# A change to a kernel

A Trainium2 kernel in raw Bass. Each change is traced through the code before it is run; then its result is given, and at the end why.

## The inputs

From the reference program:

~~~python
D_MODEL = 1024
BATCH = 1
SEQ = 1024
DEPTH = 1
ATTN_HEAD_DIM = 64
ATTN_WIDTH = D_MODEL // 2
ATTN_HEADS = ATTN_WIDTH // ATTN_HEAD_DIM
HGRN_EXPAND = 128
HGRN_WIDTH = D_MODEL - ATTN_WIDTH
HGRN_HEADS = HGRN_WIDTH // HGRN_EXPAND
HGRN_HEAD_V = HGRN_WIDTH // HGRN_HEADS
IN_SPLITS = (ATTN_WIDTH, ATTN_WIDTH, ATTN_WIDTH, ATTN_HEADS,
             HGRN_WIDTH, HGRN_WIDTH, HGRN_WIDTH, HGRN_WIDTH)
IN_PROJ_WIDTH = 3 * ATTN_WIDTH + ATTN_HEADS + 4 * HGRN_WIDTH
Q_BLOCK = 128
HGRN_CHUNK = 64
N_GROUPS = 4
EXPERTS_PER_GROUP = 4
N_EXPERTS = N_GROUPS * EXPERTS_PER_GROUP
TOP_K_IN_GROUP = 2
D_EXPERT = D_MODEL // 2
NORM_EPS = 1e-6
kernel_name = "hybrid_fox_hgrn2_hmoe_adaln_layer"
_drawn_inputs = setup_inputs
def setup_inputs(seed: int = 0) -> dict:
    key = jax.random.key(seed)
    ks = jax.random.split(key, 21)
    f32 = jnp.float32
    def nrm(k, shape, s):
        return jax.random.normal(k, shape, f32) * s
    return {
        "x": nrm(ks[0], (BATCH, SEQ, D_MODEL), 1.0),
        "c": nrm(ks[1], (BATCH, D_MODEL), 1.0),
        "w_ada": nrm(ks[2], (DEPTH, D_MODEL, 6 * D_MODEL), D_MODEL ** -0.5),
        "b_ada": nrm(ks[3], (DEPTH, 6 * D_MODEL), 0.02),
        "norm1_g": 1.0 + nrm(ks[4], (DEPTH, D_MODEL), 0.02),
        "w_in": nrm(ks[5], (DEPTH, D_MODEL, IN_PROJ_WIDTH), D_MODEL ** -0.5),
        "b_fox": 1.0 + nrm(ks[6], (DEPTH, ATTN_HEADS), 0.1),
        "q_norm_g": 1.0 + nrm(ks[7], (DEPTH, ATTN_HEAD_DIM), 0.02),
        "k_norm_g": 1.0 + nrm(ks[8], (DEPTH, ATTN_HEAD_DIM), 0.02),
        "attn_out_g": 1.0 + nrm(ks[9], (DEPTH, ATTN_WIDTH), 0.02),
        "hgrn_lb": nrm(ks[10], (DEPTH + 1, HGRN_WIDTH), 1.0),
        "hgrn_out_g": 1.0 + nrm(ks[11], (DEPTH, HGRN_WIDTH), 0.02),
        "w_out": nrm(ks[12], (DEPTH, D_MODEL, D_MODEL), D_MODEL ** -0.5),
        "norm2_g": 1.0 + nrm(ks[13], (DEPTH, D_MODEL), 0.02),
        "w_router_group": nrm(ks[14], (DEPTH, D_MODEL, N_GROUPS), D_MODEL ** -0.5),
        "b_router_group": nrm(ks[15], (DEPTH, N_GROUPS), 0.01),
        "w_router_expert": nrm(ks[16], (DEPTH, D_MODEL, N_EXPERTS), D_MODEL ** -0.5),
        "b_router_expert": nrm(ks[17], (DEPTH, N_EXPERTS), 0.01),
        "w_gate": nrm(ks[18], (DEPTH, N_EXPERTS, D_MODEL, D_EXPERT), D_MODEL ** -0.5),
        "w_up": nrm(ks[19], (DEPTH, N_EXPERTS, D_MODEL, D_EXPERT), D_MODEL ** -0.5),
        "w_down": nrm(ks[20], (DEPTH, N_EXPERTS, D_EXPERT, D_MODEL), D_EXPERT ** -0.5),
    }
def setup_inputs(seed=0):
    import zlib
    import numpy as np
    out = dict(_drawn_inputs(seed))
    spreads = {}
    factors = {'norm1_g': 3.594,
     'q_norm_g': 8.0,
     'k_norm_g': 7.905,
     'attn_out_g': 34.152,
     'hgrn_out_g': 16.491,
     'b_router_group': 64.0,
     'b_router_expert': 64.0,
     'b_fox': 2.854,
     'norm2_g': 8.0}
    for name, (base, spread) in spreads.items():
        noise = np.random.default_rng([zlib.crc32(name.encode()), seed]).standard_normal(out[name].shape)
        drawn = base * np.exp(spread * noise) if base else spread * noise
        out[name] = jnp.asarray(drawn.astype(out[name].dtype))
    for name, factor in factors.items():
        out[name] = (out[name] * factor).astype(out[name].dtype)
    return out
~~~

## The kernel

This version passes the check below. Parts that the changes do not touch are left out, as marked.

~~~python
from contextlib import ExitStack
import concourse.bass as bass
from concourse import mybir
P = 128
D = 1024
KD = D // P
SEQ = 1024
NT = SEQ // P
HALF = 512
AH, DH = 8, 64
AW = AH * DH
AUG = DH + 2
# ... lines 13 to 18 left out
F = 512
KF = F // P
# ... lines 21 to 39 left out
    def did(self, ins):
        ins.then_inc(self.sem, 1)
        self.n += 1
    def done(self):
        self.eng.wait_ge(self.sem, self.base + self.n)
    def then(self, ins):
        self.did(ins)
        self.done()
# ... lines 48 to 54 left out
def one(ap, keep=0):
    if len(ap.shape) == 3 + keep:
        return ap.rearrange("p a c t -> p (a c) t" if keep else "p a t -> p (a t)")
    return ap
def over(ap, axis, shape):
    return ap.unsqueeze(axis).broadcast_to(shape)
def build(nc, a):
    with ExitStack() as kernel_memory:
        def keep(name, shape, dt=F32):
            return kernel_memory.enter_context(nc.sbuf_tensor(name, shape, dt))
        PASSED[:] = [kernel_memory.enter_context(nc.semaphore("passed"))]
        ps = kernel_memory.enter_context(nc.psum_tensor("ps", [P, 8, HALF], F32))
        c = {
# ... lines 68 to 75 left out
            "ncum": keep("ncum", [P, NT, AH]),
# ... lines 77 to 81 left out
        with ExitStack() as m:
            for n in ("ao", "ho"):
                c[n] = m.enter_context(nc.sbuf_tensor(n, [P, NT, AW], F32))
            with ExitStack() as mh:
# ... lines 86 to 88 left out
                c["wq"] = mh.enter_context(nc.sbuf_tensor("wq", [P, KD, 3, DH], F32))
                with ExitStack() as mw:
                    cols = mw.enter_context(nc.sbuf_tensor("cols", [P, KD * (4 * DK + AH)], F32))
                    c["wt"] = cols[:, 0:2 * KD * DK].rearrange("p (k a n) -> p k a n", k=KD, a=2)
                    c["wv"] = cols[:, 2 * KD * DK:].rearrange("p (k n) -> p k n", k=KD)
                    c["raw"] = cols[:, 0:2 * NT * 3 * DH].rearrange("p (a t n) -> p a t n", a=2, t=NT)
# ... lines 95 to 107 left out
def load_attention_head(sp, a, c, h):
    w_in = a["w_in"][0].rearrange("(k p) n -> p k n", p=P)
    for n, col in enumerate((C_AQ, C_AK, C_AV)):
        sp.dma_start(c["wq"][:, :, n], w_in[:, :, ds(h * DH + col, DH)]).then_inc(c["s_wq"], 16)
def project(pe, c, ps, i, bank):
    for k in range(KD):
        last = pe.matmul(ps[:, bank, 0:3 * DH], c["hT"][:, k, i * P:(i + 1) * P],
                         c["wq"][:, k].rearrange("p a d -> p (a d)"), start=(k == 0), stop=(k == KD - 1))
    last.then_inc(c["s_apj"], 1)
def normalise(nc, a, c, ps):
    with ExitStack() as m:
        def sb(name, shape, dt=F32):
            return m.enter_context(nc.sbuf_tensor(name, shape, dt))
# ... lines 121 to 129 left out
        ss, rs = sb("ss", [P, NT]), sb("rs", [P, NT])
# ... lines 131 to 135 left out
        s_cexp, s_v, s_sq, s_rt, s_h, s_tr, s_ev0, s_ev1 = (
# ... lines 137 to 142 left out
        with nc.Block() as block:
# ... lines 144 to 173 left out
            def _(act):
# ... lines 175 to 181 left out
                for i in range(NT):
# ... lines 183 to 185 left out
                    act.activation(sq[:, :], xt[:, i], ACT.Square, accum_out=ss[:, i:i + 1]).then_inc(s_sq, 1)
                    act.wait_ge(s_sq, i + 1)
                    act.activation(rs[:, i:i + 1], ss[:, i:i + 1], ACT.Sqrt, scale=1.0 / D,
                                   bias=c["eps"][:, :]).then_inc(s_rt, 1)
# ... lines 190 to 200 left out
            def _(dve):
# ... lines 202 to 204 left out
                v.then(dve.reciprocal(cexp[:, :], cexp[:, :]))
                v.then(dve.tensor_tensor(c["scol"][:, :], cexp[:, :], ccol[:, :], ALU.mult))
                dve.tensor_copy(csil[:, :, :], over(c["scol"][:, :], 2, [P, KD, P])).then_inc(s_csil, 1)
# ... lines 208 to 214 left out
                for i in range(NT):
                    dve.wait_ge(s_rt, i + 1)
                    v.then(dve.reciprocal(rs[:, i:i + 1], rs[:, i:i + 1]))
# ... lines 218 to 251 left out
            def _(pe):
                def product(n):
                    r = order[n]
                    pe.wait_ge(s_w[r], 16)
                    if n >= 2:
                        pe.wait_ge(s_rc, n - 1)
                    for k in range(KD):
                        last = pe.matmul(ps[:, n % 2], csil[:, k], wada[:, n % 3, k], start=(k == 0), stop=(k == KD - 1))
                    last.then_inc(s_row, 1)
# ... lines 261 to 270 left out
                for i in range(NT):
# ... lines 272 to 279 left out
                    for n in range(2):
                        if i == ADA_AT[n]:
                            product(n)
# ... lines 283 to 287 left out
                product(2)
                product(3)
# ... lines 290 to 292 left out
def hgrn(nc, a, c, ps):
    with ExitStack() as m:
        def sb(name, shape, dt=F32):
            return m.enter_context(nc.sbuf_tensor(name, shape, dt))
# ... lines 297 to 317 left out
        ss, rs = sb("hss", [P, NT]), sb("hrs", [P, NT])
        s_wt, s_wv, s_k = c["s_wt"], c["s_wv"], sem("h_k")
# ... lines 320 to 327 left out
        s_sub, s_raw, s_ss, s_rt = sem("h_sub"), sem("h_raw"), sem("h_ss"), sem("h_rt")
# ... lines 329 to 331 left out
        with nc.Block() as block:
            @block.sync
            def _(sp):
                sp.dma_start(lbx[:, :, :], a["hgrn_lb"].rearrange("l (h p) -> p l h", p=P),
                             allow_slow_non_contiguous=True).then_inc(s_k, 16)
                sp.dma_start(gout[:, :], a["hgrn_out_g"][0].partition_broadcast(P)).then_inc(s_k, 16)
                sp.dma_start(wv[:, :, 2 * DK:], w_in[:, :, C_AF:C_AF + AH]).then_inc(s_k, 16)
                load_attention_head(sp, a, c, 0)
                with sp.Fori(1, GH) as h:
# ... lines 341 to 352 left out
            def _(act):
                act.wait_ge(s_k, 48)
                act.wait_ge(s_sub, 1)
                act.activation(lbw[:, :, :], lbw[:, :, :], ACT.Exp).then_inc(s_a, 1)
                def copy_out(u, h, par):
# ... lines 358 to 369 left out
                    else:
                        act.copy(xv[:, par, u - 4], bank[:, 0:2 * DK]).then_inc(s_e, 1)
                        if isinstance(h, int):
# ... lines 373 to 385 left out
                def head(h, more):
                    nxt = (h + 1) % 2
                    def units(*us):
                        for u in us:
                            if more:
                                copy_out(u, h + 1, nxt)
                            elif u < NT:
                                act.wait_ge(c["s_apj"], u + 1)
                                act.copy(c["raw"][:, 0, u], ps[:, 6 + u % 2, 0:3 * DH]).then_inc(c["s_acp"], 1)
# ... lines 395 to 398 left out
                    for l in range(2, LEVELS):
                        factor(l, h)
                        units(*COPY_AFTER[l])
                        if l == 4 and more:
                            log_f(h + 1)
                    if more:
# ... lines 405 to 413 left out
                    act.activation(rs[:, :], ss[:, :], ACT.Sqrt, scale=1.0 / DK, bias=c["eps"][:, :]).then_inc(s_rt, 1)
# ... lines 415 to 420 left out
                with act.Fori(0, GH - 1) as h:
# ... lines 422 to 424 left out
            def _(dve):
                dve.wait_ge(s_k, 48)
                v = Steps(dve, s_v)
                v.then(dve.tensor_tensor(lb[:, :], lbx[:, 0], lbx[:, 1], ALU.max))
                dve.tensor_tensor(lbw[:, :, :], lbx[:, :, :], over(lb[:, :], 1, [P, 2, GH]),
# ... lines 430 to 432 left out
                v.then(dve.reciprocal(oml[:, :], oml[:, :]))
# ... lines 434 to 438 left out
                v.then(dve.tensor_tensor(tf[:, :], tf[:, :], c["before"][:, :], ALU.mult))
# ... lines 440 to 445 left out
                def sigmoid_f(h):
# ... lines 447 to 449 left out
                    v.did(dve.reciprocal(u, u))
                def gates(h):
# ... lines 452 to 455 left out
                    v.then_alone(dve.reciprocal(k, k))
# ... lines 457 to 487 left out
                def take_scores(l, h):
                    wait_alone(dve, s_g, h * (LEVELS + 1) + l + 2)
                    for b in range(2):
                        v.did(dve.copy_predicated(
                            sc[:, 4 * b:4 * b + 4], over(masks[:, l], 1, [P, 4, P]),
# ... lines 493 to 500 left out
                def output_gate(h):
# ... lines 502 to 505 left out
                    v.then_alone(dve.reciprocal(g, g))
                    v.then(dve.tensor_tensor(g, g, hg[:, :, DK:], ALU.mult))
                    v.then(dve.tensor_tensor(g, g, over(gout[:, ds(h * DK, DK)], 1, [P, NT, DK]), ALU.mult))
                def output(h):
                    g = one(ug[:, h % 2], 1)
                    dve.wait_ge(s_os, 2 * h + 2)
                    dve.tensor_reduce(ss[:, :], sc[:, :, :], X, ALU.add).then_inc(s_ss, 1)
                    dve.wait_ge(s_rt, h + 1)
                    v.then(dve.reciprocal(rs[:, :], rs[:, :]))
                    v.then(dve.tensor_tensor(g, g, over(rs[:, :], 2, [P, NT, DK]), ALU.mult))
# ... lines 516 to 522 left out
                def head(h, more):
# ... lines 524 to 528 left out
                    for b in range(2):
                        v.did(dve.tensor_tensor(sc[:, 4 * b:4 * b + 4], ps[:, GR[0] + b].rearrange("p (c t) -> p c t", t=P),
                                                over(c["ident"][:, :], 1, [P, 4, P]), ALU.mult))
# ... lines 532 to 546 left out
                    if more:
# ... lines 548 to 551 left out
                    if more:
# ... lines 553 to 559 left out
                    if more:
# ... lines 561 to 563 left out
                    if more:
# ... lines 565 to 568 left out
                    assert v.n == V_STEPS or not more, v.n
# ... lines 570 to 579 left out
                with dve.Fori(0, GH - 1) as h:
# ... lines 581 to 583 left out
            def _(pe):
                def unit(u, h, ahead):
# ... lines 586 to 588 left out
                    if u == 4:
                        pe.wait_ge(s_wv, h * 32 + 32 * ahead + 32)
                        if not ahead:
                            pe.wait_ge(s_k, 48)
# ... lines 593 to 620 left out
                def head(h, more):
                    def units(*us):
                        for u in us:
                            if more:
# ... lines 625 to 663 left out
                with pe.Fori(0, GH - 1) as h:
# ... lines 665 to 670 left out
def attention(nc, a, c, ps):
    with ExitStack() as m:
        def sb(name, shape, dt=F32):
            return m.enter_context(nc.sbuf_tensor(name, shape, dt))
# ... lines 675 to 677 left out
        raw = c["raw"]
        sqr = sb("sqr", [P, NT, 2 * DH])
        qk = sb("qk", [P, NT, 2, AUG])
# ... lines 681 to 683 left out
        o = sb("o", [P, NT, DH])
        osq = sb("osq", [P, NT, DH])
        nm, rsum = sb("nm", [P, NT]), sb("rsum", [P, NT])
        rin, oss = sb("rin", [P, NT]), sb("oss", [P, NT])
        ss = sb("ass", [P, NT, 2])
        gqk = sb("gqk", [P, 2, DH])
# ... lines 690 to 694 left out
        s_k, s_w, s_ada_w = sem("a_k"), c["s_wq"], sem("a_adaw")
        s_pj, s_cp = c["s_apj"], c["s_acp"]
# ... lines 697 to 699 left out
        s_acc, s_ada, s_adae, s_v, s_pool = (sem(f"a_{n}") for n in ("acc", "ada", "adae", "v", "pool"))
# ... lines 701 to 705 left out
        s_rt, s_oss, s_ort = sem("a_rt"), sem("a_oss"), sem("a_ort")
# ... lines 707 to 710 left out
        first = [sum(len(x) for x in groups[:qi]) for qi in range(NT)]
# ... lines 712 to 720 left out
        with nc.Block() as block:
            @block.sync
            def _(sp):
                sp.dma_start(bfox[:, :], a["b_fox"][0].partition_broadcast(P)).then_inc(s_k, 16)
                sp.dma_start(gqk[:, 0], a["q_norm_g"][0].partition_broadcast(P)).then_inc(s_k, 16)
                sp.dma_start(gqk[:, 1], a["k_norm_g"][0].partition_broadcast(P)).then_inc(s_k, 16)
                sp.dma_start(gatt[:, :], a["attn_out_g"][0].partition_broadcast(P)).then_inc(s_k, 16)
# ... lines 728 to 731 left out
                with sp.Fori(1, AH) as h:
# ... lines 733 to 739 left out
            def _(pool):
                pool.memset(blank[:, :], 0.0).then_inc(s_blank, 1)
                pool.wait_ge(s_blank, 1)
                with pool.Fori(MINT, MAXT) as t:
                    pool.dma_start(a["y_dram"][ds(t * P, P), :], blank[:, :]).then_inc(s_bl, 16)
                v = Steps(pool, s_pool)
                def half(h):
# ... lines 747 to 749 left out
                    v.then(pool.tensor_tensor(wada[:, :, :], wada[:, :, :],
                                              over(c["scol"][:, :], 2, [P, KD, HALF]), ALU.mult))
# ... lines 752 to 756 left out
                with pool.Fori(0, AH) as h:
# ... lines 758 to 760 left out
            def _(act):
                def copy_out(i, h, par):
# ... lines 763 to 766 left out
                    act.copy(raw[:, par, i], ps[:, 7, 0:3 * DH]).then_inc(s_cp, 1)
                def square(i, h, par):
                    wait_alone(act, s_cp, h * NT + i + 1)
                    for n in range(2):
                        cols = slice(n * DH, (n + 1) * DH)
                        act.activation(sqr[:, i, cols], one(raw[:, par], 1)[:, i, cols], ACT.Square,
                                       accum_out=ss[:, i, n:n + 1]).then_inc(s_pje, 1)
# ... lines 774 to 776 left out
                def qk_root(h):
                    act.wait_ge(s_pje, h * 2 * NT + 2 * NT)
                    act.activation(ss[:, :, :], ss[:, :, :], ACT.Sqrt, scale=1.0 / DH, bias=c["eps"][:, :]).then_inc(s_rt, 1)
                def out_root(h):
                    act.wait_ge(s_oss, h + 1)
                    act.activation(oss[:, :], oss[:, :], ACT.Sqrt, scale=1.0 / DH, bias=c["eps"][:, :]).then_inc(s_ort, 1)
                def head(h, prev, more):
                    for i in range(NT):
                        act.wait_ge(s_nm, h * NT + i + 1)
                        act.wait_ge(s_t, h * NG + (first[i - 1] if i >= 2 else 0) + 1)
                        act.activation(p[:, i % 2, 0:(i + 1) * P], scores(i)[:, 0:(i + 1) * P], ACT.Exp,
                                       bias=nm[:, i:i + 1], accum_out=rsum[:, i:i + 1]).then_inc(s_p, 1)
                        if more:
# ... lines 790 to 793 left out
                        for n, (g, size) in enumerate(groups[i]):
                            q = first[i] + n
                            if q % 2 == 0:
                                copy_group(act, act.copy, q, size, h, s_te0)
                        if more:
                            for j in PROJECT[i][1:]:
                                copy_out(j, h + 1, (h + 1) % 2)
                            for j in PROJECT[i]:
                                square(j, h + 1, (h + 1) % 2)
                            if i == 4:
                                qk_root(h + 1)
                        if prev and i == 3:
# ... lines 806 to 818 stand in the diff
                with act.Fori(1, AH - 1) as h:
                    head(h, True, True)
                head(AH - 1, True, False)
                out_root(AH - 1)
            @block.vector
# ... lines 824 to 832 stand in the diff
                v.then(dve.tensor_tensor(lf[:, :, :], mn[:, :, :], ab[:, :, :], ALU.subtract))
                for i in range(1, NT):
                    v.then(dve.tensor_tensor(pre[:, i], pre[:, i - 1], lf[:, i - 1], ALU.add))
                dve.nop().then_inc(s_cum, 1)
                dve.wait_ge(s_cs, 1)
                cm = ps[:, 5, 0:NT * AH].rearrange("p (t h) -> p t h", h=AH)
                v.did(dve.tensor_copy(c["cum"][:, :, :], cm))
# ... lines 840 to 855 stand in the diff
                    v.done()
                    v.then(dve.tensor_tensor(qk[:, :, 1, 0:DH], qk[:, :, 1, 0:DH],
                                             over(gqk[:, 1], 1, [P, NT, DH]), ALU.mult))
                    dve.nop().then_inc(s_norm, 1)
                def k_out(h):
                    for b in range(2):
                        dve.wait_ge(s_kt, 2 * h + b + 1)
                        dve.tensor_copy(kT[:, b * HALF:(b + 1) * HALF], ps[0:AUG, b]).then_inc(s_kT, 1)
                def divide(h):
                    dve.wait_ge(s_pv, h * NT + NT + 1)
                    v.then(dve.tensor_tensor(o[:, :, :], ps[:, 6].rearrange("p (t d) -> p t d", d=DH),
                                             over(rin[:, :], 2, [P, NT, DH]), ALU.mult))
# ... lines 868 to 872 left out
                def out_norm(h):
                    dve.wait_ge(s_ort, h + 1)
                    v.then(dve.reciprocal(oss[:, :], oss[:, :]))
                    v.then(dve.tensor_tensor(o[:, :, :], o[:, :, :], over(oss[:, :], 2, [P, NT, DH]), ALU.mult))
                    v.did(dve.tensor_tensor(c["ao"][:, :, ds(h * DH, DH)], o[:, :, :],
                                            over(gatt[:, ds(h * DH, DH)], 1, [P, NT, DH]), ALU.mult))
                def odd_groups(i, h):
                    for n, (g, size) in enumerate(groups[i]):
                        q = first[i] + n
                        if q % 2:
                            copy_group(dve, dve.tensor_copy, q, size, h, s_te1)
                def head(h, prev, more):
                    for i in range(NT):
                        dve.wait_ge(s_s, h * NT + i + 1)
                        d = scores(i)[:, i * P:(i + 1) * P]
# ... lines 888 to 894 stand in the diff
                            odd_groups(i - 1, h)
                        if prev:
                            for at, part in enumerate((divide, out_squares, out_sums, None, out_norm)):
                                if part and at == i:
                                    part(h - 1)
                        if more and i == 5:
                            norm_a(h + 1)
                        if more and i == 6:
                            norm_b(h + 1)
                    if more:
                        k_out(h + 1)
# ... lines 906 to 912 stand in the diff
                before_heads = v.n
                with dve.Fori(1, AH - 1) as h:
                    v.base, v.n = before_heads - A_STEPS + h * A_STEPS, 0
                    head(h, True, True)
                    assert v.n == A_STEPS, v.n
                v.base, v.n = before_heads + (AH - 2) * A_STEPS, 0
                head(AH - 1, True, False)
                for part in (divide, out_squares, out_sums, out_norm):
                    part(AH - 1)
            @block.tensor
            def _(pe):
# ... lines 924 to 932 left out
                def turn(i, h):
                    pe.wait_ge(s_p, h * NT + i + 2)
                    for n, (g, size) in enumerate(groups[i]):
                        q = first[i] + n
# ... lines 937 to 943 left out
                def values(i, h):
                    if i == 0:
                        pe.wait_ge(s_o1, h + 1)
                    v = raw[:, h % 2]
                    if len(v.shape) == 4:
                        v = v.rearrange("p a t n -> p (a t) n")
                    last_q = first[i] + len(groups[i]) - 1
# ... lines 951 to 953 left out
                    for kb in range(i + 1):
                        q = first[i] + kb // 4
                        last = pe.matmul(ps[:, 6, i * DH:(i + 1) * DH], pT[:, q % 4, kb % 4],
                                         v[:, kb, 2 * DH:3 * DH], start=(kb == 0), stop=(kb == i))
                    last.then_inc(s_pv, 1)
                def ada(h):
                    pe.wait_ge(s_acc, h + 1)
                    pe.matmul(ps[:, 7], c["ones"][:, :], acc[:, :], start=True, stop=True).then_inc(s_ada, 1)
                def turn_k(h):
                    for b in range(2):
                        for i in range(4):
                            last = pe.transpose(ps[0:AUG, b, i * P:(i + 1) * P], qk[:, 4 * b + i, 1], c["ident"][:, :])
                        last.then_inc(s_kt, 1)
                def turn_q(b, h):
                    for i in range(4):
                        last = pe.transpose(ps[0:AUG, (7, 0)[b], i * P:(i + 1) * P], qk[:, 4 * b + i, 0], c["ident"][:, :])
                    last.then_inc(s_qt, 1)
# ... lines 971 to 984 stand in the diff
                        if more:
                            for j in PROJECT[i][:1]:
                                project_next(j, h)
                        if 0 < i < NT - 1:
                            score(i + 1, h)
                        if more and i == NT - 1:
# ... lines 991 to 997 stand in the diff
                            for j in PROJECT[i][1:]:
                                project_next(j, h)
                            if i == NT - 1:
                                pe.wait_ge(s_kT, 2 * h + 3)
# ... lines 1002 to 1007 stand in the diff
                          start=True, stop=False)
                pe.matmul(ps[:, 5, 0:NT * AH], c["ones"][:, :], pre[:, :, :].rearrange("p t h -> p (t h)"),
                          start=False, stop=True).then_inc(s_cs, 1)
                pe.wait_ge(s_norm, 1)
                turn_k(0)
                turn_q(0, 0)
                pe.wait_ge(s_kT, 1)
                turn_q(1, 0)
                head(0, True)
                with pe.Fori(1, AH - 1) as h:
# ... lines 1018 to 1021 left out
def project_out(nc, a, c, ps):
    with ExitStack() as m:
        def sb(name, shape, dt=F32):
            return m.enter_context(nc.sbuf_tensor(name, shape, dt))
# ... lines 1026 to 1035 left out
        ss, rs = sb("oss2", [P, 1]), sb("ors", [P, 1])
        s_k, s_x, s_cat, s_ct, s_cte, s_mm = (sem(f"o_{n}") for n in ("k", "x", "cat", "ct", "cte", "mm"))
        s_x1, s_sq, s_h2, s_st, s_ht, s_hte, s_r, s_re, s_v, s_y = (
            sem(f"o_{n}") for n in ("x1", "sq", "h2", "st", "ht", "hte", "r", "re", "v", "y"))
        s_rt, s_wh, s_wl, s_ctl = (sem(f"o_{n}") for n in ("rt", "wh", "wl", "ctl"))
        x3 = a["x"].rearrange("b s d -> (b s) d")
        with nc.Block() as block:
            @block.sync
            def _(sp):
                sp.dma_start(wr[:, :, 0:G], a["w_router_group"][0].rearrange("(k p) n -> p k n", p=P)).then_inc(s_k, 16)
                sp.dma_start(wr[:, :, G:NR], a["w_router_expert"][0].rearrange("(k p) n -> p k n", p=P)).then_inc(s_k, 16)
                sp.dma_start(g2[:, :], a["norm2_g"][0].partition_broadcast(P)).then_inc(s_k, 16)
                sp.dma_start(c["brt"][:, 0:G], a["b_router_group"][0].partition_broadcast(P)).then_inc(s_k, 16)
                sp.dma_start(c["brt"][:, G:NR], a["b_router_expert"][0].partition_broadcast(P)).then_inc(s_k, 16)
# ... lines 1050 to 1054 left out
                with sp.Fori(1, NT) as i:
# ... lines 1056 to 1061 left out
            def _(pool):
# ... lines 1063 to 1066 left out
                with pool.Fori(1, NT) as i:
# ... lines 1068 to 1071 left out
            def _(act):
                def cat_out(i):
                    for b in range(2):
                        act.wait_ge(s_ct, 2 * i + b + 1)
                        if not (isinstance(i, int) and i == 0):
# ... lines 1077 to 1083 left out
                def square(i):
                    act.wait_ge(s_x1, i + 1)
                    act.activation(sq[:, :], x1[:, :], ACT.Square, accum_out=ss[:, :]).then_inc(s_sq, 1)
                    act.wait_ge(s_sq, i + 1)
                    act.activation(rs[:, :], ss[:, :], ACT.Sqrt, scale=1.0 / D, bias=c["eps"][:, :]).then_inc(s_rt, 1)
# ... lines 1089 to 1093 left out
                square(0)
                with act.Fori(1, NT - 1) as i:
                    cat_out(i + 1)
                    h_out(i - 1)
                    square(i)
                h_out(NT - 2)
                square(NT - 1)
                h_out(NT - 1)
            @block.vector
            def _(dve):
                v = Steps(dve, s_v)
                dve.wait_ge(s_k, 80)
                v.then(dve.scalar_tensor_tensor(g2[:, :], c["mod"][:, 2], 1.0, g2[:, :], ALU.add, ALU.mult))
                start = v.n
                def cat_rest(i):
                    for b in range(2):
                        dve.wait_ge(s_cte, 2 * i + b + 1)
                        half = slice(4 * b, 4 * b + 4)
                        dve.tensor_tensor(cat_low[:, half].rearrange("p k t -> p (k t)"), ps[:, b],
                                          cat_high[:, half].rearrange("p k t -> p (k t)").bitcast(F32),
                                          ALU.subtract).then_inc(s_ctl, 1)
                def logits(i):
# ... lines 1116 to 1122 stand in the diff
                    dve.wait_ge(s_x, 16 * i + 16)
                    if not first:
                        dve.wait_ge(s_st, 32 * i)
                    for b in range(2):
                        dve.wait_ge(s_mm, 2 * i + b + 1)
                        cols = slice(b * HALF, (b + 1) * HALF)
                        v.did(dve.tensor_tensor(x1[:, cols], ps[:, 2 + b], c["mod"][:, 0, cols], ALU.mult))
# ... lines 1130 to 1137 stand in the diff
                        dve.wait_ge(s_ht, 2 * i)
                    v.then(dve.scalar_tensor_tensor(h2[:, :], x1[:, :], rs[:, :], g2[:, :], ALU.mult, ALU.mult))
                    dve.tensor_tensor(h2[:, :], h2[:, :], c["mod"][:, 1], ALU.add).then_inc(s_h2, 1)
                cat_rest(0)
# ... lines 1142 to 1151 stand in the diff
                def turn_cat(i):
                    pe.wait_ge(s_cat, 2 * i + 2)
                    for b in range(2):
                        if not (isinstance(i, int) and i == 0):
                            pe.wait_ge(s_ctl, 2 * i - 1 + b)
                        for k in range(4):
                            last = pe.transpose(ps[:, b, k * P:(k + 1) * P],
                                                cat[:, (4 * b + k) * P:(4 * b + k + 1) * P], c["ident"][:, :])
                        last.then_inc(s_ct, 1)
                def product(i):
                    pe.wait_ge(s_ctl, 2 * i + 2)
                    first = isinstance(i, int) and i == 0
                    if not first:
                        pe.wait_ge(s_y, i)
                    for k in range(KD):
                        if first:
                            pe.wait_ge(s_wl, k + 1)
                        for b in range(2):
                            cols = slice(b * HALF, (b + 1) * HALF)
                            pe.matmul(ps[:, 2 + b], cat_high[:, k], wo_high[:, k, cols], start=(k == 0), stop=False)
                            pe.matmul(ps[:, 2 + b], cat_high[:, k], wo_low[:, k, cols], start=False, stop=False)
                            last = pe.matmul(ps[:, 2 + b], cat_low[:, k], wo_high[:, k, cols], start=False,
# ... lines 1174 to 1180 stand in the diff
                        for k in range(4):
# ... lines 1182 to 1187 stand in the diff
                        last = pe.matmul(ps[:, 6, 0:NR], h2T[:, k], wr[:, k], start=(k == 0), stop=(k == KD - 1))
                    last.then_inc(s_r, 1)
                for s, n in ((s_hte, 2), (s_re, 1), (s_r, 1)):
# ... lines 1191 to 1205 stand in the diff
def experts(nc, a, c, ps):
    with ExitStack() as m:
        def sb(name, shape, dt=F32):
            return m.enter_context(nc.sbuf_tensor(name, shape, dt))
        def sem(name):
            return m.enter_context(nc.semaphore(name))
        slot = sb("slot", [P, 2, NT], I32)
        wts = sb("wts", [P, 2, NT])
        raw = [sb("raw_g", [P, KD, F]), sb("raw_u", [P, KD, F]), sb("raw_d", [P, KF, D])]
        high = [sb("high_g", [P, KD, F], F32R), sb("high_u", [P, KD, F], F32R), sb("high_d", [P, KF, D], F32R)]
        low = [sb("low_g", [P, KD, F], F32R), sb("low_u", [P, KD, F], F32R), sb("low_d", [P, KF, D], F32R)]
# ... lines 1217 to 1229 left out
        def x1_half(part):
            return raw[part][:, :, :].rearrange("p k n -> p (k n)").rearrange("p (t d) -> p t d", d=D)
        def chunk(t, j):
            k = t.shape[1] // CH
            return t[:, j * k:(j + 1) * k].rearrange("p k n -> p (k n)")
        def load(sp, part, e):
            sp.dma_start(raw[part][:, :, :], weights[part][ds(e, 1)].rearrange("e p k n -> p (e k) n")
                         ).then_inc(s_raw[part], 16)
        def round_high(act, part, r):
            act.wait_ge(s_raw[part], r * 16 + 16)
            for j in range(CH):
                act.copy(chunk(high[part], j), chunk(raw[part], j)).then_inc(s_hi[part], 1)
        def take_low(dve, part, r):
            for j in range(CH):
                dve.wait_ge(s_hi[part], r * CH + j + 1)
                dve.tensor_tensor(chunk(low[part], j), chunk(raw[part], j), chunk(high[part], j).bitcast(F32),
                                  ALU.subtract).then_inc(s_lo[part], 1)
        with ExitStack() as r:
            def rb(name, shape, dt=F32):
                return r.enter_context(nc.sbuf_tensor(name, shape, dt))
# ... lines 1250 to 1272 left out
            with nc.Block() as block:
# ... lines 1274 to 1295 left out
                def _(dve):
                    v = Steps(dve, s_v)
                    def choose(onehot, values, top):
                        v.then(dve.tensor_reduce(top[:, :], values[:, :, :], X, ALU.max))
                        v.then(dve.tensor_tensor(eq[:, :, :], values[:, :, :], over(top[:, :], 2, T4), ALU.is_equal))
                        v.then(dve.tensor_scalar(eq[:, :, :], eq[:, :, :], -float(G), float(G), ALU.mult, ALU.add))
                        v.then(dve.tensor_tensor(eq[:, :, :], eq[:, :, :], over(f4[:, :], 1, T4), ALU.add))
                        v.then(dve.tensor_reduce(idx[:, :], eq[:, :, :], X, ALU.min))
                        v.then(dve.tensor_tensor(onehot[:, :, :], eq[:, :, :], over(idx[:, :], 2, T4), ALU.is_equal))
# ... lines 1305 to 1313 left out
                    v.did(dve.tensor_tensor(d4[:, :, :], gl, over(mx[:, :], 2, T4), ALU.subtract))
                    v.done()
                    dve.nop().then_inc(s_d4, 1)
                    v.then(dve.tensor_tensor(prod[:, :, :, :],
                                             L[:, :, G:NR].rearrange("p t (g e) -> p t e g", g=G),
                                             over(ohg[:, :, :], 2, [P, NT, EG, G]), ALU.mult))
# ... lines 1320 to 1325 left out
                    for o, oh in ((o1, oh1), (o2, oh2)):
                        v.did(dve.tensor_tensor(o[:, :, :].rearrange("p t (g e) -> p t g e", g=G),
                                                over(ohg[:, :, :], 3, [P, NT, G, EG]),
                                                over(oh[:, :, :], 2, [P, NT, G, EG]), ALU.mult))
# ... lines 1330 to 1338 left out
                    v.then(dve.tensor_tensor(cmp8[:, :, :], over(ps[:, 1, 0:NE], 2, [P, NE, NT]),
                                             over(f8[:, 0:NT], 1, [P, NE, NT]), ALU.is_gt))
# ... lines 1341 to 1347 left out
                    v.then(dve.tensor_tensor(cmpt[:, :, :], over(prk[:, :], 1, [P, TS, NE]),
                                             over(f32_[:, :], 2, [P, TS, NE]), ALU.is_le))
# ... lines 1350 to 1354 left out
                    v.then(dve.tensor_tensor(cmpt[:, :, :], over(exq[:, :], 1, [P, TS, NE]),
                                             over(f32_[:, :], 2, [P, TS, NE]), ALU.is_equal))
# ... lines 1357 to 1362 left out
                    v.then(dve.tensor_tensor(rk[:, :, :], rk[:, :, :], over(exc[:, :], 1, [P, NT, NE]), ALU.add))
                    for n, o in enumerate((o1, o2)):
# ... lines 1365 to 1372 left out
                        v.did(dve.tensor_tensor(at_lane[:, n], over(f128[:, :], 1, [P, NT, P]),
                                                over(lanef[:, n], 2, [P, NT, P]), ALU.is_equal))
                        v.then(dve.tensor_tensor(at_tile[:, n], over(f32_[:, :], 1, [P, NT, TS]),
                                                 over(tilef[:, n], 2, [P, NT, TS]), ALU.is_equal))
                        v.then(dve.tensor_tensor(at_tile[:, n], at_tile[:, n], over(tokf[:, :], 2, [P, NT, TS]), ALU.mult))
# ... lines 1378 to 1380 left out
                    v.then(dve.reciprocal(sm[:, :], sm[:, :]))
                    v.then(dve.tensor_scalar(t1[:, :], w1[:, :], 1.0, None, ALU.add))
                    v.then(dve.reciprocal(t1[:, :], t1[:, :]))
# ... lines 1384 to 1400 left out
        with ExitStack() as t_:
            def tb(name, shape, dt=F32):
                return t_.enter_context(nc.sbuf_tensor(name, shape, dt))
# ... lines 1404 to 1413 left out
            with nc.Block() as block:
                @block.sync
                def _(sp):
# ... lines 1417 to 1428 left out
                    with sp.Fori(2, m_) as r:
# ... lines 1430 to 1436 left out
                def _(pool):
# ... lines 1438 to 1444 left out
                    with pool.Fori(1, end_t + 2) as t:
# ... lines 1446 to 1448 left out
                def _(act):
# ... lines 1450 to 1472 left out
                    def tile(t, first):
                        if not first:
                            act.wait_ge(s_act, t)
                        gate_out(t)
                        new = table(t + 1, fresh, 1)
                        renew(0, t, t + 1, new)
                        act.wait_ge(s_umm, t * CH + CH)
                        x_out(t + 1)
                        renew(1, t, t + 1, new)
                        a_out(t)
                        if not first:
                            store(t - 1)
                            renew(2, t - 1, t, table(t, fresh, 1))
# ... lines 1486 to 1490 left out
                    with act.Fori(1, end_t + 1) as t:
# ... lines 1492 to 1495 left out
                def _(dve):
# ... lines 1497 to 1526 left out
                    def tile(t, first):
                        new = table(t + 1, fresh, 1)
                        renew(0, t + 1, new)
                        if not first:
                            dve.wait_ge(s_at, t)
                        gated(t)
                        x_low(t + 1)
                        renew(1, t + 1, new)
                        if not first:
                            y_out(t - 1)
                        a_low(t)
                        if not first:
                            renew(2, t, table(t, fresh, 1))
# ... lines 1540 to 1544 left out
                    with dve.Fori(1, end_t + 1) as t:
# ... lines 1546 to 1548 left out
                def _(pe):
                    end_t = pe.value_load(end[0:1, 0:1], min_val=1, max_val=MAXT - 1)
                    def product(out, xs, k, part, cols, first, last_):
                        (h_, l_), wh, wl = xs, high[part][:, k, cols], low[part][:, k, cols]
                        pe.matmul(out, h_[:, k], wh, start=first, stop=False)
                        pe.matmul(out, h_[:, k], wl, start=False, stop=False)
                        return pe.matmul(out, l_[:, k], wh, start=False, stop=last_)
# ... lines 1556 to 1561 left out
                    def gate_up(t, r):
                        pe.wait_ge(s_xl, 2 * t + 2)
                        if not isinstance(t, int):
                            pe.wait_ge(s_act, t)
                        for part in range(2):
                            for k in range(KD):
                                if k % 2 == 0:
                                    pe.wait_ge(s_lo[part], r * CH + LEAD + k // 2 + 1)
                                last = product(ps[:, part], (xh, xl), k, part, slice(0, F), k == 0, k == KD - 1)
                                if k % 2:
                                    last.then_inc(used[part], 1)
                    def down(t, r):
                        pe.wait_ge(s_al, t + 1)
                        pe.wait_ge(s_y, 2 * t + 1)
                        for k in range(KF):
                            pe.wait_ge(s_lo[2], r * CH + LEAD + k + 1)
                            for b in range(2):
                                last = product(ps[:, 2 + b], (ah, al), k, 2, slice(b * HALF, (b + 1) * HALF),
# ... lines 1580 to 1592 left out
                    with pe.Fori(1, end_t + 1) as t:
# ... lines 1594 to 1598 left out
        with ExitStack() as t_:
            def tb(name, shape, dt=F32):
                return t_.enter_context(nc.sbuf_tensor(name, shape, dt))
# ... lines 1602 to 1640 left out
def kernel(**inputs):
# ... lines 1642 to 1647 left out
    for name in _INS:
        arr = _np.ascontiguousarray(inputs[name])
        arrays[f"in_{name}_dram"] = arr
        args[name] = nc.dram_tensor(f"in_{name}_dram", arr.shape, _mybir.dt.from_np(arr.dtype), kind="ExternalInput").ap()
    args["out"] = nc.dram_tensor("out_dram", (1, SEQ, D), _mybir.dt.float32, kind="ExternalOutput").ap()
    for name, shape, dt in (("x1_dram", (SEQ, D), F32), ("h2_dram", (SEQ, D), F32),
                            ("y_dram", (MAXT * P, D), F32)):
        args[name] = nc.dram_tensor(name, shape, dt, kind="Internal").ap()
# ... lines 1656 to 1658 left out
~~~

## The check

Each version is built for the chip and then run in the instruction-level simulator with its race detector on. The run must end, and the outputs must be finite and agree with the reference within bounds. A version can fail by a data race, a semaphore race, a deadlock, NaN or inf, wrong values, a read of memory that it has not written, or a refusal by the build. The simulator fills memory that was never written with NaN and refuses most reads of bytes that still belong to an earlier tile. The race detector takes semaphore waits and drains, with what follows from them, as order. Queue order serves between TensorE's matmuls and transposes, except in the row-tile case below; on another engine it does not order a compute instruction's write after an earlier compute instruction's read, whatever the distance. It also counts as data races, when nothing orders them, two engines on one PSUM bank and 32-partition quadrant, reads included; two matmuls from different row tiles of one tiling mode into one bank and quadrant; and two Pool instructions in which different Q7 cores both read or both write the same 16 partitions, the cores being counted from each operand's start partition. A wait on an engine's compute instruction covers its earlier compute instructions. Most reads of SBUF or PSUM bytes last written under another tensor's name are refused, padding included.

## Change 1, to the kernel above

~~~diff
--- before.py
+++ after.py
@@ -806,13 +806,13 @@
                             out_root(h - 1)
                     if more:
                         q_out(1, h + 1)
+                for i in range(NT):
+                    square(i, 0, 0)
+                qk_root(0)
                 act.wait_ge(s_ab, 1)
                 act.activation(ab[:, :, :], ab[:, :, :], ACT.Exp, scale=-1.0).then_inc(s_lf, 1)
                 act.wait_ge(s_lf, 1)
                 act.activation(ab[:, :, :], ab[:, :, :], ACT.Ln, bias=1.0).then_inc(s_lf, 1)
-                for i in range(NT):
-                    square(i, 0, 0)
-                qk_root(0)
                 for b in range(2):
                     q_out(b, 0)
                 head(0, False, True)
@@ -824,9 +824,20 @@
             def _(dve):
                 v = Steps(dve, s_v)
                 dve.wait_ge(s_k, 64)
+                def norm_a(h):
+                    dve.wait_ge(s_cp, h * NT + NT)
+                    r = raw[:, h % 2]
+                    if len(r.shape) == 4:
+                        r = r.rearrange("p a t n -> p (a t) n")
+                    dve.wait_ge(s_rt, h + 1)
+                    v.then(dve.reciprocal(ss[:, :, :], ss[:, :, :]))
+                    v.did(dve.tensor_tensor(qk[:, :, :, 0:DH], r[:, :, 0:2 * DH].rearrange("p t (a d) -> p t a d", a=2),
+                                            over(ss[:, :, :], 3, [P, NT, 2, DH]), ALU.mult))
+                v.then(dve.scalar_tensor_tensor(gqk[:, 1], gqk[:, 0], DH ** -0.5, gqk[:, 1], ALU.mult, ALU.mult))
                 v.then(dve.tensor_tensor(z[:, :, :], z[:, :, :], over(bfox[:, :], 1, [P, NT, AH]), ALU.add))
                 v.did(dve.tensor_scalar(mn[:, :, :], z[:, :, :], 0.0, None, ALU.min))
                 dve.scalar_tensor_tensor(ab[:, :, :], z[:, :, :], -1.0, z[:, :, :], ALU.mult, ALU.max).then_inc(s_ab, 1)
+                norm_a(0)
                 dve.wait_ge(s_lf, 2)
                 v.done()
                 v.did(dve.memset(pre[:, 0, :], 0.0))
@@ -840,16 +851,6 @@
                 v.did(dve.tensor_scalar(c["ncum"][:, :, :], cm, -1.0, None, ALU.mult))
                 v.did(dve.memset(qk[:, :, 0, AUG - 1:AUG], 1.0))
                 v.did(dve.memset(qk[:, :, 1, AUG - 2:AUG - 1], 1.0))
-                v.then(dve.scalar_tensor_tensor(gqk[:, 1], gqk[:, 0], DH ** -0.5, gqk[:, 1], ALU.mult, ALU.mult))
-                def norm_a(h):
-                    dve.wait_ge(s_cp, h * NT + NT)
-                    r = raw[:, h % 2]
-                    if len(r.shape) == 4:
-                        r = r.rearrange("p a t n -> p (a t) n")
-                    dve.wait_ge(s_rt, h + 1)
-                    v.then(dve.reciprocal(ss[:, :, :], ss[:, :, :]))
-                    v.did(dve.tensor_tensor(qk[:, :, :, 0:DH], r[:, :, 0:2 * DH].rearrange("p t (a d) -> p t a d", a=2),
-                                            over(ss[:, :, :], 3, [P, NT, 2, DH]), ALU.mult))
                 def norm_b(h):
                     v.did(dve.tensor_copy(qk[:, :, 0, DH:DH + 1], c["cum"][:, :, ds(h, 1)]))
                     v.did(dve.tensor_copy(qk[:, :, 1, DH + 1:DH + 2], c["ncum"][:, :, ds(h, 1)]))
@@ -888,7 +889,7 @@
                         v.then(dve.tensor_tensor(d, d, c["causal"][:, :], ALU.add))
                         dve.tensor_reduce(nm[:, i:i + 1], scores(i)[:, 0:(i + 1) * P], X, ALU.max,
                                           negate=True).then_inc(s_nm, 1)
-                        if i == 0:
+                        if i == 6:
                             dve.wait_ge(s_ada, h + 2)
                             dve.tensor_copy(mod[:, ds(h, 1)], ps[:, 7:8]).then_inc(s_adae, 1)
                         if i:
@@ -906,7 +907,6 @@
                     odd_groups(NT - 1, h)
                     dve.wait_ge(s_p, h * NT + NT + 1)
                     v.then(dve.reciprocal(rin[:, :], rsum[:, :]))
-                norm_a(0)
                 norm_b(0)
                 k_out(0)
                 head(0, False, True)
@@ -971,14 +971,12 @@
                 def project_next(i, h):
                     if i == 0:
                         pe.wait_ge(s_w, 48 * h + 96)
-                        pe.wait_ge(s_adae, h + 1)
                     pe.wait_ge(s_cp, h * NT + NT + i)
                     project(pe, c, ps, i, 7)
                 def head(h, more):
                     pe.wait_ge(s_kT, 2 * h + 2)
                     pe.wait_ge(s_qT, 2 * h + 2)
                     score(0, h)
-                    ada(h)
                     for i in range(NT):
                         if i == 0:
                             score(1, h)
@@ -991,7 +989,7 @@
                             pe.wait_ge(s_norm, h + 2)
                             pe.wait_ge(s_p, h * NT + i + 1)
                             turn_k(h + 1)
-                            pe.wait_ge(s_cp, h * NT + 2 * NT)
+                            pe.wait_ge(s_adae, h + 1)
                             turn_q(0, h + 1)
                         turn(i, h)
                         if more:
@@ -1002,6 +1000,10 @@
                                 turn_q(1, h + 1)
                         if i:
                             values(i - 1, h)
+                        if i == 5:
+                            if more:
+                                pe.wait_ge(s_cp, h * NT + 2 * NT)
+                            ada(h)
                     values(NT - 1, h)
                 pe.wait_ge(s_cum, 1)
                 pe.matmul(ps[:, 5, 0:NT * AH], c["upto"][:, :], lf[:, :, :].rearrange("p t h -> p (t h)"),
@@ -1116,7 +1118,8 @@
                     dve.wait_ge(s_r, i + 2)
                     dve.tensor_tensor(c["lg"][:, ds(i, 1)], ps[:, 6:7, 0:NR], c["brt"][:, :].unsqueeze(1),
                                       ALU.add).then_inc(s_re, 1)
-                def tile(i, first, last=False):
+                def tile(i, last=False):
+                    first, second = (isinstance(i, int) and i == n for n in range(2))
                     v.base, v.n = start + 4 * i, 0
                     if not last:
                         cat_rest(i + 1)
@@ -1130,8 +1133,8 @@
                     v.done()
                     dve.nop().then_inc(s_y, 1)
                     dve.tensor_tensor(x1[:, :], x1[:, :], xt[:, :], ALU.add).then_inc(s_x1, 1)
-                    if not first:
-                        logits(i - 1)
+                    if not (first or second):
+                        logits(i - 2)
                     dve.wait_ge(s_rt, i + 1)
                     v.then(dve.reciprocal(rs[:, :], rs[:, :]))
                     if not first:
@@ -1142,10 +1145,12 @@
                 for k in range(KD):
                     dve.wait_ge(s_wh, k + 1)
                     dve.tensor_tensor(wo_low[:, k], wo[:, k], wo_high[:, k].bitcast(F32), ALU.subtract).then_inc(s_wl, 1)
-                tile(0, True)
-                with dve.Fori(1, NT - 1) as i:
-                    tile(i, False)
-                tile(NT - 1, False, True)
+                tile(0)
+                tile(1)
+                with dve.Fori(2, NT - 1) as i:
+                    tile(i)
+                tile(NT - 1, True)
+                logits(NT - 2)
                 logits(NT - 1)
             @block.tensor
             def _(pe):
@@ -1174,7 +1179,7 @@
                                              stop=(k == KD - 1))
                             if k == KD - 1:
                                 last.then_inc(s_mm, 1)
-                def route(i):
+                def turn_h(i):
                     pe.wait_ge(s_h2, i + 1)
                     for b in range(2):
                         pe.wait_ge(s_hte, 2 * i + 1 + b)
@@ -1182,6 +1187,7 @@
                             last = pe.transpose(ps[:, 4 + b, k * P:(k + 1) * P],
                                                 h2[:, (4 * b + k) * P:(4 * b + k + 1) * P], c["ident"][:, :])
                         last.then_inc(s_ht, 1)
+                def route(i):
                     pe.wait_ge(s_hte, 2 * i + 4)
                     pe.wait_ge(s_re, i + 1)
                     for k in range(KD):
@@ -1191,15 +1197,22 @@
                     for _ in range(n):
                         pe.nop().then_inc(s, 1)
                 turn_cat(0)
-                pe.wait_ge(s_k, 80)
                 product(0)
                 turn_cat(1)
-                with pe.Fori(1, NT - 1) as i:
+                product(1)
+                turn_cat(2)
+                turn_h(0)
+                pe.wait_ge(s_k, 80)
+                with pe.Fori(2, NT - 1) as i:
                     product(i)
                     turn_cat(i + 1)
-                    route(i - 1)
+                    route(i - 2)
+                    turn_h(i - 1)
                 product(NT - 1)
+                route(NT - 3)
+                turn_h(NT - 2)
                 route(NT - 2)
+                turn_h(NT - 1)
                 route(NT - 1)
 def flat(ap):
     return ap.rearrange("p a n -> p (a n)")
~~~

### Trace

1. Hunks in order.
 - ACT, attention: `square(i, 0, 0)` and `qk_root(0)` move ahead of `act.wait_ge(s_ab, 1)`; buffers `sqr`, `ss`, `raw[:, 0]`; semaphores s_pje, s_rt.
 - DVE: the definition of `norm_a` and the gqk scaling move up, and `norm_a(0)` now follows the s_ab increment; `ss`, `qk`, `gqk`.
 - DVE head: the copy of bank 7 into `mod` moves from i == 0 to i == 6; s_ada, s_adae.
 - PE: `project_next` loses its s_adae wait; `ada(h)` moves from after `score(0, h)` to the end of i == 5, behind an s_cp wait when `more`; at i == 7 the wait before `turn_q(0, h + 1)` becomes s_adae. Bank 7.
 - project_out, DVE: `logits` lags by two tiles, and tile 1 is peeled.
 - project_out, PE: `route` splits into `turn_h` and `route`, reordered; the s_k wait moves. Banks 4, 5, 6.

2. ACT's early squares. Is `raw[:, 0]` ready? `wait_alone(act, s_cp, h * NT + i + 1)` asks for 1 to 8, counted by the copies in hgrn's block. `qk_root(0)` waits `s_pje` 16, which the sixteen squares supply, so every column of `ss` is written before the root. Nothing in this group reads `ab`. DVE increments s_ab before it enters `norm_a(0)`, so ACT (squares, root, then s_ab) and DVE (s_ab, then s_rt 1) do not form a cycle.

3. DVE's early `norm_a(0)`. It waits s_cp 8 and s_rt 1, then takes the reciprocal of `ss` under `then`, then writes `qk[:, :, :, 0:DH]` under `did`. The memsets touch columns 65 and 64, which are disjoint from 0 to 63. The next `v.done()`, after `s_lf` 2, covers the product. The in-place k scaling in `norm_b` has its own `v.done()`. The gqk product reads both gqk rows; the four DMAs shown give 4 × 16 = 64, which `dve.wait_ge(s_k, 64)` takes first, and its `then` completes it before use.
 Could head 0's squares for head 1 overwrite `ss` under `norm_a(0)`'s read? ACT reaches them after a wait on s_nm, and that DVE reduce follows completed steps. That order holds. The number of v steps before the heads is the same, and `before_heads` is read from `v.n` anyway.

4. Bank 7, head h with `more`. `project_next(0, h)` now waits only on weights and s_cp. What last used bank 7? `turn_q(0, h)`, read by `q_out`; the head opens with `pe.wait_ge(s_qT, 2 * h + 2)`, covering both q copies. The earlier `mod` copy, of head h-1, was awaited through s_adae before that `turn_q`. For h = 0 only the q transposes precede it. The removed wait is replaced by these.

5. The new `ada(h)`. For h = 0 it waits s_cp 16, all eight projections of head 1 copied. Are they all issued by then? ACT calls `qk_root(h + 1)` at i == 4 after the squares of PROJECT[0..4], needing sixteen of them, so PROJECT is exhausted by i = 4. Also `turn(5, h)` waits s_p `h*NT + 7`; the DVE wait for `h*NT + NT + 1` after all eight rows shows one extra count, so this is row 5's exponent, which ACT issues after row 4's copies. The bank is therefore free of PE writes and ACT reads.
 In head 7 no projections exist, and the s_qT wait serves.

6. Does the DVE wait at i == 6 hang? Before it DVE has issued nm rows 0 to 6 and `odd_groups(4)` at i = 5. PE needs for `ada`: `turn(5)` (row 5's exponent, nm 5) and `values(4)`, with groups q = 4, 5 (first = 0, 1, 2, 3, 4, 6, 8, 10). Odd q = 5 was copied at DVE i = 5. The reuse waits in `turn` are left out; with q = 6, 7 any buffer of depth two or more looks back to at most 4, 5, which are copied. `pe.wait_ge(s_acc, h + 1)` depends on Pool, whose own s_ada condition is left out, yet ada(h-1) is issued a head earlier. So s_ada arrives.
 Then PE at i = 7 waits s_norm h+2 (DVE `norm_b` at i = 6, after the copy), s_p of row 6, and s_adae h+1 (the same DVE pass). Nothing DVE does at i = 6 waits for PE's i = 7. The s_ada count `h + 2` carries the old offset of one, unaltered since each head still increments once.

7. At i = 7, s_adae h+1 replaces s_cp h*8+16. The DVE copy followed `ada`, which followed that s_cp wait, so both orders are implied before `turn_q(0, h + 1)` overwrites bank 7. The only engines on bank 7 between `ada` and `turn_q` are PE, then DVE. The Trainium skill's PSUM page makes same-bank access by two engines an error; these waits separate them.
 ACT's `copy_out` reuse of `raw` was not resting on s_adae alone: the s_nm wait precedes it on ACT, and PE's earlier `values` are covered by the projection increment, which ACT must await to read bank 7.

8. project_out start. PE: `product(0)`, `turn_cat(1)`, `product(1)` (s_ctl 4, s_y 1 from DVE tile 0), `turn_cat(2)` (s_ctl 3 and 4), `turn_h(0)` (s_h2 1; s_hte 1 and 2 from the nops). Does any of these need s_k? `wr` is read only in `route`, which is after `pe.wait_ge(s_k, 80)`, and five DMAs make 80.
 DVE tile(1): `cat_rest(2)`, s_mm 4, no logits, s_rt 2. ACT at i = 1 does `cat_out(2)`, `h_out(0)` (s_ht 2 from `turn_h(0)`), `square(1)`. This advances.

9. First loop trip, i = 2. PE: `product(2)` (s_ctl 6, s_y 2), `turn_cat(3)`, `route(0)` (s_hte 4, s_re 1; s_r becomes 2), `turn_h(1)` (s_h2 2, s_hte 3 and 4). DVE tile(2): x1, then `logits(0)` waits s_r 2 and raises s_re to 2; then s_rt 3, which ACT gives after `h_out(1)`, needing `turn_h(1)`, not logits; then s_ht 4. At i = 3 `route(1)` needs s_hte 6 and s_re 2, both supplied. Every trip shifts all counts by one tile.

10. Tail. `product(7)`: s_ctl 16, s_y 7, both from tile 6. `route(5)`: s_hte 14, s_re 6 (`logits(4)` in tile 6). `turn_h(6)`: s_h2 7. DVE tile 7: `logits(5)` waits s_r 7, then s_rt 8 through `h_out(6)` and `square(7)`, s_ht 14, h2 → s_h2 8. `route(6)`: s_hte 16, s_re 7. `turn_h(7)`: s_h2 8. `logits(6)`: s_r 8. `route(7)`: s_hte 18, s_re 8. `logits(7)`: s_r 9. All supplied.

11. Buffers there. Is `h2T` overwritten while `route` reads it? `turn_h(i)` is always issued after `route(i - 1)` (1 after 0, 6 after 5, 7 after 6). The skill's TensorE page says matmuls complete in program order, so the s_ht that `h_out(i)` awaits covers that route. Banks 4 and 5 are guarded by s_hte, bank 6 by s_re, h2 by `dve.wait_ge(s_ht, 2 * i)`. DVE steps per tile remain four: two products, reciprocal, scaled product, matching `start + 4 * i`; `logits` adds none. `c["lg"]` receives rows 0 to 7 once each.

12. No fault is met. The riskiest new access is `ada(h)` writing bank 7 after the projections; `pe.wait_ge(s_cp, h * NT + 2 * NT)` closes it, with `pe.wait_ge(s_adae, h + 1)` behind it. The forecast is a pass, with residual risk in left-out wait lines.

Verdict before the run: it passes the check (chance of passing: 89 in 100).

### Result

The version failed with a data race.

~~~text
RaceCondition: Single-core race (core 0)
READ(cum) without proper synchronization with prior op WRITE(cum) which is DVE instruction #366, but this READ is only synchronized with DVE instructions through #365.
Prior Instruction I-2827 : DVE TensorCopy wait:S[a_cs]>=1 out=[dt.float32@cum_set:[[64, 128], [1, 64]]] in=[dt.float32@ps_set+2560:[[4096, 128], [1, 64]]]  update:S[a_v]++1
Current Instruction I-2831 : DVE TensorCopy out=[dt.float32@qk_set+64:[[1056, 128], [132, 8]]] in=[dt.float32@cum_set:[[64, 128], [8, 8]]]  update:S[a_v]++1
~~~

## Trying a fix

The message says that the current instruction, I-2831, reads `cum` in `norm_b(0)` (the eight-element copy into `qk` column 64), while the prior one, I-2827, DVE #366, wrote `cum` from `cm`; the reader is ordered only through #365. I-2827 is issued under `v.did`, as are the `ncum` write and the two `qk` memsets after it. Formerly the gqk scaling under `v.then` and the reciprocal in `norm_a(0)` stood between, and their waits covered all four. The change moved both up and left no wait before `norm_b(0)`. The `ncum` read one line later has the same slip. A DVE wait must cover both writes before the first read. One `v.done()` in front of `norm_b(0)` supplies it; later heads also have awaited steps between.

~~~diff
--- before.py
+++ after.py
@@ -908,4 +908,5 @@
                     dve.wait_ge(s_p, h * NT + NT + 1)
                     v.then(dve.reciprocal(rin[:, :], rsum[:, :]))
+                v.done()
                 norm_b(0)
                 k_out(0)
~~~

`v.done()` waits for every counted step, so the writes of `cum` and `ncum` and both memsets complete before `norm_b(0)` reads. It adds no increment, so `before_heads` and `A_STEPS` hold, and everything it awaits has already been issued, so it cannot deadlock. The first fault stopped the run before the heads: the moved `ada(h)` on bank 7 and the reordered routes in `project_out` are untested. Their printed counts agree; left-out lines carry the remaining risk. Chance of passing: 87 in 100.

The patched version passed the check.

The pass confirms that the missing wait was the only fault the check met; the version was not run on a chip. `v.done()` cures it and keeps the whole change. It also orders the two `qk` memsets before `norm_b(0)`, which does not read them; a wait right after the `ncum` write would do. The cause's "must cover both writes before the first read" is too strong: `ncum` needs cover only before its own read.

## Why change 1 failed

The deciding rule comes from the stated check: on DVE, queue order does not serve, so a read of bytes that an earlier DVE instruction wrote needs a covering wait or an explicit drain after that write. `did` only increments; `then` also waits for the full count. Before the change, two such waits stood between both writes and `norm_b(0)`: the gqk `then` and the reciprocal's `then` in `norm_a(0)`. Either was enough, and the change moved both.

On a chip: the Trainium skill's VectorE page says the drain does not make such a read safe, but measured that one intervening DVE op removes the stale read. Three intervene here, so harm is unlikely; this case itself is not run.

The trace in hindsight. Step 3 went wrong. It said "The next `v.done()`, after `s_lf` 2, covers the product" and compared the memset columns with `qk`, so it followed only what the moved instructions themselves read and write. It assumed that nothing left behind had relied on their waits. The third hunk printed the answer: three `did` lines (the `cum` copy is the printed line just above them), then the removed `v.then` on `gqk`; the fifth hunk removed `norm_a(0)` just before `norm_b(0)`. A list of the waits that left with those two blocks would have shown the gap.

"The number of v steps before the heads is the same" is true but says nothing about where the waits stand. Step 12's "No fault is met" and its forecast of a pass were therefore false, and its ranking of bank 7 as the riskiest access was mistaken. Steps 5, 6 and 7, which decide bank 7, and steps 9 and 10, which decide the reordered routes, hold: the patched version passed with those lines as the change left them.

To carry over. When a step that ends in a wait moves earlier on a queue whose order the check does not take, such as DVE's, list every instruction that its wait used to cover and no longer does. For each one, find another wait before the first later instruction that depends on it, be it a reader of what it wrote or a writer of bytes that it read or wrote.
